# A change to a kernel

A Trainium2 kernel in Tile. Each change is traced through the code before it is run; then its result is given, and at the end why.

## The inputs

From the reference program:

~~~python
D_MODEL = 1024
BATCH = 1
SEQ = 2048
DEPTH = 1
D_INNER = D_MODEL
HEAD_DIM = 64
N_HEADS = D_INNER // HEAD_DIM
N_MIXERS = 2
GRID_W = 64
NA_ROWS = 8
NA_COLS = 16
NA_QBLOCK = 16
NA_KBLOCK = NA_QBLOCK + NA_COLS
DIL_PAIRS = ((128, 1), (512, 4), (2048, 16))
N_DIL_GROUPS = len(DIL_PAIRS)
RMS_EPS = 1e-6
NEG_INF = -1e30
kernel_name = "hybrid_natten_dilated_encoder"
_drawn_inputs = setup_inputs
def setup_inputs(seed: int = 0) -> dict:
    key = jax.random.key(seed)
    ks = jax.random.split(key, 10)
    f32 = jnp.float32
    n_in_a = 4 * D_INNER
    n_in_b = (3 * N_DIL_GROUPS + 1) * D_INNER
    return {
        "x": jax.random.normal(ks[0], (BATCH, SEQ, D_MODEL), f32),
        "norm_0": 1.0 + 0.02 * jax.random.normal(ks[1], (D_MODEL,), f32),
        "w_in_0": jax.random.normal(ks[2], (D_MODEL, n_in_a), f32) * D_MODEL ** -0.5,
        "rpb_0": 0.02 * jax.random.normal(ks[3], (N_HEADS, 2 * NA_ROWS - 1, 2 * NA_COLS - 1), f32),
        "w_out_0": jax.random.normal(ks[4], (D_INNER, D_MODEL), f32) * D_INNER ** -0.5,
        "norm_1": 1.0 + 0.02 * jax.random.normal(ks[5], (D_MODEL,), f32),
        "w_in_1": jax.random.normal(ks[6], (D_MODEL, n_in_b), f32) * D_MODEL ** -0.5,
        "w_out_1": jax.random.normal(ks[7], (D_INNER, D_MODEL), f32) * D_INNER ** -0.5,
        "norm_f": 1.0 + 0.02 * jax.random.normal(ks[8], (D_MODEL,), f32),
    }
def setup_inputs(seed=0):
    import zlib
    import numpy as np
    out = dict(_drawn_inputs(seed))
    spreads = {}
    factors = {'norm_0': 8.0, 'rpb_0': 24.106, 'norm_f': 8.985}
    for name, (base, spread) in spreads.items():
        noise = np.random.default_rng([zlib.crc32(name.encode()), seed]).standard_normal(out[name].shape)
        drawn = base * np.exp(spread * noise) if base else spread * noise
        out[name] = __import__('jax').numpy.asarray(drawn.astype(out[name].dtype))
    for name, factor in factors.items():
        out[name] = (out[name] * factor).astype(out[name].dtype)
    return out
~~~

## The kernel

This version passes the check below. Parts that the changes do not touch are left out, as marked.

~~~python
from contextlib import ExitStack
import numpy as np
import concourse.bass as bass
import concourse.tile as tile
from concourse import mybir
from concourse._compat import with_exitstack
from concourse.masks import make_identity
F32 = mybir.dt.float32
F32R = mybir.dt.float32r
BF16 = mybir.dt.bfloat16
I32 = mybir.dt.int32
AF = mybir.ActivationFunctionType
OP = mybir.AluOpType
PSUM = bass.MemoryType.PSUM
DRAM = bass.MemoryType.DRAM
S, D, H, HD = 2048, 1024, 16, 64
ROWS, GW, KH, KW = 32, 64, 8, 16
NK = D // 128
NU = 4 * D // 256
NP = H // 2
RPB_ROWS, RPB_W = 26, 32
EPS = 1e-6
ROOT = (0.703952253, 2.38924456)
ROOT_K = 2 * (2 * ROOT[0]) ** 2
NF_SCALE = -2 * ROOT[0] * 0.375 * ROOT_K ** 2
NEG = -1e30
RES_BUFS, RES_EARLY = 3, 1
KEY_ROWS = [(0, 11), (4, 19), (12, 27), (20, 32)]
KEY_COLS = [(0, 24), (8, 40), (24, 56), (40, 64)]
ROW_TYPE = [0, 1, 1, 2]
COL_TYPE = [0, 1, 1, 2]
TYPE_ROWS = [(0, 11), (-4, 11), (-4, 8)]
TYPE_COLS = [(0, 24), (-8, 24), (-8, 16)]
MASK_N = [[(u1 - u0) * (v1 - v0) for v0, v1 in TYPE_COLS] for u0, u1 in TYPE_ROWS]
MASK_ALL = sum(sum(n) for n in MASK_N[:2])
LAST_ALL = sum(MASK_N[2])
KINDS = {"q": 0, "k": 4, "v": 8, "g": 12}
def mask_table():
    out = []
    for t, (u0, u1) in enumerate(TYPE_ROWS):
        T = (0, 1, 3)[t]
        for c, (v0, v1) in enumerate(TYPE_COLS):
            C = (0, 1, 3)[c]
# ... lines 44 to 51 left out
def strips(C):
    out = []
    for s in range(KEY_COLS[C][0] // 8, KEY_COLS[C][1] // 8):
        halves = [h for h in range(2) if abs(2 * C + h - s) <= 1]
        out.append((s, s - KEY_COLS[C][0] // 8, halves[0] * 64, len(halves) * 64))
    return out
@with_exitstack
def build(ctx, tc, x, xr, xt, wg, rpb, last, w_out, n0, nf, masks, out):
    nc = tc.nc
    ctx.enter_context(tc.manual_schedule())
    dram = ctx.enter_context(tc.tile_pool(name="dram", bufs=1, space=DRAM))
    qd = [dram.tile([128, S], F32, name=f"qd{p}") for p in range(NP)]
    kd = [dram.tile([128, S], F32, name=f"kd{p}") for p in range(NP)]
    sgd = [dram.tile([128, S], F32, name=f"sgd{p}") for p in range(NP)]
    vd = [dram.tile([4, S, 128], F32, name=f"vd{u}") for u in range(2)]
    ogd = [dram.tile([128, 4, NP, 128], F32, name=f"ogd{T}") for T in range(4)]
    def pool(name, bufs):
        p = ctx.enter_context(tc.tile_pool(name=name, bufs=bufs))
        return lambda shape, dt, nm: p.tile(shape, dt, name=nm, tag=name)
    one = ctx.enter_context(tc.tile_pool(name="one", bufs=1))
# ... lines 72 to 78 left out
    def vh(shape, dt, nm):
        if not vhalf:
            t = vp([128, 1024], dt, nm)
            vhalf.extend((t[:, :512], t[:, 512:]))
        return vhalf.pop(0)
# ... lines 84 to 89 left out
    def sixths():
        t = pt([128, 3072], F32R, "sixths")
        return [t[:, i * 512:i * 512 + 512] for i in range(6)]
# ... lines 93 to 95 left out
    tiny = ctx.enter_context(tc.tile_pool(name="tiny", bufs=6))
    banks = ctx.enter_context(tc.tile_pool(name="banks", bufs=8, space=PSUM))
    def bank(n, name):
        return banks.tile([128, n], F32, name=name, tag="bank")
# ... lines 100 to 104 left out
    ident = one.tile([128, 128], F32, name="ident")
    make_identity(nc, ident)
    ones = one.tile([128, 128], F32, name="ones")
    nc.vector.memset(ones, 1.0)
    onesr = one.tile([128, 128], F32R, name="onesr")
    rt = one.tile([128, 16], F32, name="rt")
    rth = one.tile([128, 8], F32, name="rth")
    g0 = one.tile([128, NK], F32, name="g0")
    accs = [one.tile([128, 512], F32, name=f"acc{i}") for i in range(2)]
    nc.scalar.dma_start(g0, n0)
    def rsqrt(y, m, n):
        h = tiny.tile([128, 8], I32, name="h")[:, :n]
        a = tiny.tile([128, 8], F32, name="a")[:, :n]
        nc.vector.tensor_scalar(h, m.bitcast(I32), 1, None, op0=OP.arith_shift_right)
        nc.vector.tensor_scalar(y.bitcast(I32), h, -1, 0x5F3759DF, op0=OP.mult, op1=OP.add)
        for _ in range(3):
            nc.vector.tensor_tensor(a, y, y, OP.mult)
            nc.vector.scalar_tensor_tensor(a, a, -0.5, m, op0=OP.mult, op1=OP.mult)
            nc.vector.scalar_tensor_tensor(y, a, 1.5, y, op0=OP.add, op1=OP.mult)
    MK = []
    def load_masks():
        MK.append(mkp([128, MASK_ALL], BF16, "mk"))
        nc.sync.dma_start(MK[0], masks)
# ... lines 128 to 131 left out
    def load_item(it):
        kind, a, b = it
        t = raws[it] = raw([128, 512], F32, "raw")
        asked_at[it] = now()
        if kind == "x":
            nc.sync.dma_start(t, xt[a * 128:(a + 1) * 128, b * 512:(b + 1) * 512])
        elif kind == "w":
            nc.sync.dma_start(t, wg[a[0], :, 512 * b:512 * b + 512])
        else:
            nc.sync.dma_start(t, w_out[a * 128:(a + 1) * 128, b * 512:(b + 1) * 512])
# ... lines 142 to 169 left out
    def square(t, half, tile_):
        c = t // 4
        if c not in rows:
            rows[c] = tiny.tile([128, 8], F32, name="ss")
        i = 2 * (t % 4) + half
        nc.scalar.activation(tile_, tile_, AF.Square, accum_out=rows[c][:, i:i + 1])
    def stats(c):
        ss = rows.pop(c)
        m = tiny.tile([128, 8], F32, name="m")[:, :4]
        nc.vector.tensor_tensor(m, ss[:, 0:8:2], ss[:, 1:8:2], OP.add)
        nc.vector.tensor_scalar(m, m, 1.0 / D, EPS, op0=OP.mult, op1=OP.add)
        rsqrt(rt[:, 4 * c:4 * c + 4], m, 4)
        if c < 2:
            nc.vector.tensor_scalar(rth[:, 4 * c:4 * c + 4], rt[:, 4 * c:4 * c + 4], 0.5, None, op0=OP.mult)
    dgs = {}
    def diagonal(c):
        dg = ev([128, 512], F32, "dg")
        for i in range(4):
            nc.vector.tensor_scalar(dg[:, i * 128:(i + 1) * 128], ident, rt[:, 4 * c + i:4 * c + i + 1], None,
                                    op0=OP.mult)
        dgs[c] = h, l = ev([128, 512], F32R, "dgh"), ev([128, 512], F32R, "dgl")
        nc.scalar.activation(h, dg, AF.Copy)
        nc.vector.tensor_tensor(l, dg, h.bitcast(F32), OP.subtract)
    def spread_rstd(c):
        p = bank(512, "prb")
        h, l = dgs.pop(c)
        nc.tensor.matmul(p, onesr, h, start=True, stop=False)
        nc.tensor.matmul(p, onesr, l, start=False, stop=True)
        rb[c] = rbp([128, 512], F32, "rb")
        if c < 2:
            nc.scalar.activation(lay("k", rb[c]), of("k", p), AF.Copy)
        else:
            nc.scalar.activation(rb[c], p, AF.Copy)
    def reorder_rstd(c):
        t = rbp([128, 512], F32, "rb")
        nc.scalar.activation(t.rearrange("p (s r c) -> p s r c", r=8, c=8),
                             rb[c].rearrange("p (r s c) -> p s r c", s=8, c=8), AF.Copy)
        rb[c] = t
    def units(k, j):
        return [KINDS[k] + j + i for i in range(2 if k == "v" else 1)]
# ... lines 210 to 213 left out
    for n, (k, j, ph, c) in enumerate(halves):
# ... lines 215 to 219 left out
    for n, (k, j, ph, c) in enumerate(halves):
# ... lines 221 to 226 left out
    AHEAD = 5
    clock = [0.0]
    runs = [0]
    def now():
        return clock[0] + 26 * runs[0]
# ... lines 232 to 237 left out
            def tiles_(a, b):
                return (a[0] // 2 * 2, a[1], b) if KINDS["v"] <= a[0] < KINDS["g"] else (*a, b)
# ... lines 240 to 246 left out
    def load_ahead():
        while state["loaded"] < min(len(items), state["used"] + AHEAD):
            load_item(items[state["loaded"]])
            state["loaded"] += 1
    quiet = [False]
    def consume(n, asked=False, turn=False):
        for _ in range(n):
            load_ahead()
            if attending[0] and not asked and not turn:
                return
            if state["used"] == len(items) or not may_use(items[state["used"]]):
                return
            if attending[0] and now() - asked_at[items[state["used"]]] < 36 and not asked:
                return
            it = items[state["used"]]
            state["used"] += 1
            use_item(it)
    def need(it):
        while it in items[state["used"]:]:
            before = state["used"]
            consume(1, True)
            assert state["used"] > before, (it, items[state["used"]])
    def of(kind, t):
        return t.rearrange("p (r c s) -> p r s c", c=8, s=8) if kind == "k" else t.rearrange("p (n s) -> p s n", s=8)
    def lay(kind, t):
        return t.rearrange("p (r s c) -> p r s c", s=8, c=8) if kind == "k" else t.rearrange("p (s n) -> p s n", s=8)
    later = []
    def store(key, lag, f):
        n = len(later)
        while n and later[n - 1][0] > clock[0] + lag:
            n -= 1
        later.insert(n, (clock[0] + lag, key, f))
    def due(n):
        clock[0] += n
        while later and later[0][0] <= clock[0]:
            later.pop(0)[2]()
    written = set()
    def must(*keys):
        assert all(k in written for k in keys), keys
        for n in range(len(later) - 1, -1, -1):
            if later[n][1] in keys:
                for _ in range(n + 1):
                    later.pop(0)[2]()
                break
    def evac(kind, hp, c, p, then):
        tmp = ev([128, 512], F32, "tmp")
        nc.vector.tensor_tensor(lay(kind, tmp), of(kind, p), lay(kind, rb[c]), OP.mult)
        then.append(lambda: give(kind, hp, c, tmp))
    def give(kind, hp, c, t, bank_=False):
        while sum(e[1][0] in "kqg" for e in later) > 1:
            later.pop(0)[2]()
        s = slice(c * 512, c * 512 + 512)
        written.add((kind, hp, c))
        to, at = (lambda o: lay(kind, o), of(kind, t)) if bank_ else (lambda o: o, t)
        if kind == "g":
            sg = ev([128, 512], F32, "sg")
            nc.scalar.activation(to(sg), at, AF.Tanh, scale=0.5)
            nc.vector.scalar_tensor_tensor(to(sg), to(sg), 1.0, at, op0=OP.add, op1=OP.mult)
            store(("g", hp, c), 12, lambda: nc.sync.dma_start(sgd[hp][:, s], sg))
            return
        if bank_:
            t = ev([128, 512], F32, kind)
            nc.scalar.activation(to(t), at, AF.Copy, scale=HD ** -0.5 if kind == "q" else 1.0)
        elif kind == "q":
            nc.scalar.activation(t, t, AF.Copy, scale=HD ** -0.5)
        store((kind, hp, c), 12, lambda: nc.sync.dma_start((qd if kind == "q" else kd)[hp][:, s], t))
    def group(w, a, c, n):
        p = bank(512, "pp")
        for k in range(NK):
            if k in (1, 4, 7):
                consume(1)
            b = 2 * a + k // 4
            cols = slice(k % 4 * 128, k % 4 * 128 + 128)
            need(("w", w, b))
            need(("x", k, c))
            nc.tensor.matmul(p, wh[w, b][:, cols], hh[k, c], start=(k == 0), stop=False)
            yield 1
            nc.tensor.matmul(p, wh[w, b][:, cols], hl[k, c], start=False, stop=False)
            yield 1
            nc.tensor.matmul(p, wl[w, b][:, cols], hh[k, c], start=False, stop=(k == NK - 1))
            if k % 4 == 3 and n == last_use["w", w]:
                freed.add((*w, b))
            yield 1
        return p
    def evac_v(u, t, p):
        v = ev([128, 512], F32, "v")
        nc.scalar.activation(v, p, AF.Copy, scale=rth[:, t:t + 1] if t < 8 else 0.5)
        dst = vd[u].rearrange("h n d -> n h d")[t * 128:t * 128 + 128]
        written.add(("v", u, t))
        store(("v", u, t), 8, lambda: nc.sync.dma_start(dst, v.rearrange("p (h d) -> p h d", h=4)))
    order7 = (1, 6, 2, 7, 5, 4, 3)
    uses = {1: ("A11", "B11"), 2: ("A12", "B21"), 3: ("S4", "B22"), 4: ("A22", "T4"),
            5: ("S1", "T1"), 6: ("S2", "T2"), 7: ("S3", "T3")}
    quarter = {"A11": 0, "A12": 1, "A21": 2, "A22": 3}
    def seven_products(us, c0, X1, also):
        seq = [(n, P) for n in range(len(us)) for P in order7]
        last = len(us) - 1
        A, F, B, U = {}, {}, {}, {}
        made = [0]
        def load_w(n, f):
            A[n, f] = raw([128, 512], F32, "raw")
            k, j = us[n]
            b = 512 * quarter[f]
            nc.sync.dma_start(A[n, f], wg[KINDS[k] + j, :, b:b + 512])
        def form(n, P):
            src = A[n, uses[P][0]]
            F[n, P] = t = wp([128, 2, 512], F32R, "f")
            nc.scalar.activation(t[:, 0], src, AF.Copy)
            nc.vector.tensor_tensor(t[:, 1], src, t[:, 0].bitcast(F32), OP.subtract)
        def sum_(n, f):
            a, b, o = {"S1": ("A21", "A22", OP.add), "S2": ("S1", "A11", OP.subtract),
                       "S3": ("A11", "A21", OP.subtract), "S4": ("A12", "S2", OP.subtract)}[f]
            A[n, f] = xp([128, 512], F32, "s") if f in ("S1", "S2") else A[n, {"S3": "A21", "S4": "A12"}[f]]
            nc.vector.tensor_tensor(A[n, f], A[n, a], A[n, b], o)
        def product(n, P):
            if P in (1, 6, 5):
                B[n, P] = bank(512, "pp")
                for Q in {1: (2,), 6: (7, 4), 5: (3,)}[P]:
                    B[n, Q] = B[n, P]
            x, t = X1[uses[P][1]], F.pop((n, P))
            for k in range(4):
                c = slice(k * 128, k * 128 + 128)
                for m in range(3):
                    nc.tensor.matmul(B[n, P], t[:, int(m == 2), c], x[k][int(m == 1)],
                                     start=P in (1, 6, 5) and k == 0 and m == 0, stop=k == 3 and m == 2,
                                     skip_group_check=True)
                    due(1)
        def keep(n):
            kind = us[n][0]
            U[n, 1] = ep([128, 512], F32, "p1")
            nc.scalar.activation(lay(kind, U[n, 1]), of(kind, B[n, 1]), AF.Copy)
        def add(n, i, P):
            kind = us[n][0]
            U[n, i] = xp([128, 512], F32, "u")
            nc.vector.tensor_tensor(lay(kind, U[n, i]), of(kind, B[n, P]), lay(kind, U[n, 1]), OP.add)
        def out_(n, a, c, P, u, then):
            kind, j = us[n]
            tmp = ev([128, 512], F32, "tmp")
            nc.vector.tensor_tensor(lay(kind, tmp), of(kind, B[n, P]), lay(kind, u), OP.add)
            if c0 == 0:
                nc.gpsimd.tensor_tensor(tmp, tmp, rb[c], OP.mult)
            then.append(lambda: give(kind, 2 * j + a, c, tmp))
        def ahead(i, lead=6):
            n, j = divmod(i, 7)
            if j == 5 and n + 2 <= last:
                for f in ("A21", "A22", "A11"):
                    load_w(n + 2, f)
            if j == 0 and n + 1 <= last:
                load_w(n + 1, "A12")
            while made[0] < len(seq) and made[0] <= i + lead:
                form(*seq[made[0]])
                made[0] += 1
            f = {0: "S1", 1: "S2", 2: "S3", 4: "S4"}.get(j)
            if f and n + 1 <= last:
                sum_(n + 1, f)
        def run():
            then = []
            for i, (n, P) in enumerate(seq):
                product(n, P)
                kind, j = us[n]
                now, then = then, []
                if P == 1:
                    keep(n)
                elif P == 6:
                    add(n, "2", 6)
                elif P == 2:
                    if c0 == 0:
                        evac(kind, 2 * j, c0, B[n, 2], then)
                    else:
                        then.append(lambda kind=kind, j=j, p=B[n, 2]: give(kind, 2 * j, c0, p, True))
                elif P == 7:
                    add(n, "3", 7)
                elif P == 5:
                    out_(n, 1, c0 + 1, 5, U[n, "3"], then)
                elif P == 4:
                    out_(n, 1, c0, 4, U[n, 1], then)
                elif P == 3:
                    out_(n, 0, c0 + 1, 3, U[n, "2"], then)
                for f in now:
                    f()
                ahead(i)
                also(n - last, i - 7 * n)
            for f in then:
                f()
        return ahead, run
    def gain(f, k):
        r = 4 * (int(f[1]) - 1) + k
        return g0[:, r:r + 1]
    def load_x(c0, f, k, to, cols=slice(0, 512)):
        r, c = int(f[1]) - 1, int(f[2]) - 1 + c0
        nc.sync.dma_start(to[:, cols], xt[(4 * r + k) * 128:(4 * r + k + 1) * 128, c * 512 + cols.start:c * 512 + cols.stop])
    def normed(f, c, k, t):
        nc.vector.scalar_tensor_tensor(t, t, gain(f, k), rb[c], op0=OP.mult, op1=OP.mult)
    def split_to(h, l, t, scale):
        if scale is None:
            nc.scalar.activation(h, t, AF.Copy)
            nc.vector.tensor_tensor(l, t, h.bitcast(F32), OP.subtract)
        else:
            nc.scalar.activation(h, t, AF.Copy, scale=scale)
            nc.vector.scalar_tensor_tensor(l, t, scale, h.bitcast(F32), op0=OP.mult, op1=OP.subtract)
    VR, W = {}, {}
    def load_v0(u, a, b, t=None, cols=slice(0, 512), by=nc.sync):
        key = u, a, b
        if key not in VR:
            VR[key] = t or raw([128, 512], F32, "raw")
        o = 512 * b
        by.dma_start(VR[key][:, cols], wg[KINDS["v"] + 2 * u + a, :, o + cols.start:o + cols.stop])
    def split_v(u, a, b, ks=(0, 1), by=None, fresh=True):
        t = VR[u, a, b].rearrange("p (k c) -> p k c", c=256)
        if ks[0] == 0 and (a == 0 if by is None else a == 1) and fresh:
            W[u, b] = wp([128, 2, 512], F32R, "wh"), wp([128, 2, 512], F32R, "wl")
        s, k = slice(a * 256, a * 256 + 256), slice(ks[0], ks[-1] + 1)
        h, l = W[u, b][0][:, k, s], W[u, b][1][:, k, s]
        if by is None:
            nc.scalar.activation(h, t[:, k], AF.Copy)
        else:
            by.tensor_copy(h, t[:, k])
        nc.vector.tensor_tensor(l, t[:, k], h.bitcast(F32), OP.subtract)
        if (a, ks[-1]) == (1, 1):
            for a in range(2):
                del VR[u, a, b]
    ps = {}
    def values_of(X1, u, ts, ks):
        for t in ts:
            if ks[0] == 0:
                ps[t] = bank(512, "pv")
        for k in ks:
            x = X1["B%d%d" % (k // 4 + 1, ts[0] // 4 % 2 + 1)][k % 4]
            h, l = W[u, k // 2][0][:, k % 2], W[u, k // 2][1][:, k % 2]
            for m, (a, b) in enumerate(((x[0], h), (x[0], l), (x[1], h))):
                for t in ts:
                    o = slice(t % 4 * 128, t % 4 * 128 + 128)
                    nc.tensor.matmul(ps[t], a[:, o], b, start=k == 0 and m == 0, stop=k == NK - 1 and m == 2)
                    due(1)
    def place_of(slot_):
        return slot_[0]([128, slot_[1]], F32R, "t")[:, :512] if isinstance(slot_, tuple) else slot_
    X2 = {}
    L2 = {}
    more_rows = {}
    def stage_one():
        us = [("k", j) for j in range(4)] + [(k, j) for j in range(4) for k in "qg"]
        X1 = {f: [(xs([128, 512], F32R, "h"), xs([128, 512], F32R, "l")) for _ in range(4)]
              for f in ("B12", "B11", "B21", "B22")}
        spot = mkp([128, 3, 512], F32, "spot")
        land = {f: [p([128, n], F32, "land")[:, :512] for _ in range(4)]
                for f, p, n in (("x22", xp, 512), ("x11", vh, 512))}
        land["x12"] = [kp([128, 960], F32, "land")[:, :512] for _ in range(2)] + [xp([128, 512], F32, "land") for _ in range(2)]
        sixth = sixths()
        land["x21"] = [spot[:, k] for k in range(3)] + [lp([128, 512], F32, "land")]
        slots = [(mp, 512)] * 8 + [(sp, 512)] * 2 + sixth[:2] + [(vh, 512)] * 4
        slots += sixth[2:] + [(mp, 512)] * 2 + [(qp, 512)] * 2
        def load(f, k):
            load_x(0, f, k, land[f][k])
        def split(f, t, k, scale=None):
            if f == "T1":
                X1.setdefault(f, []).append((xs([128, 512], F32R, "h"), xs([128, 512], F32R, "l")))
            elif f[0] == "T":
                X1.setdefault(f, []).append((place_of(slots.pop(0)), place_of(slots.pop(0))))
            split_to(*X1[f][k], t, scale and gain(scale, k))
        rows_in = {}
        def load_rows(*hs):
            for t, j in hs:
                rows_in[t, j] = mp([128, 512], F32, "row")
                nc.sync.dma_start(rows_in[t, j], xr[t * 128:t * 128 + 128, 512 * j:512 * j + 512])
        def square_rows(*hs):
            for t, j in hs:
                square(t, j, rows_in.pop((t, j)))
        def also(n, i):
            m = n + len(us) - 1
            if (m, i) == (4, 0):
                reorder_rstd(0)
# ... lines 518 to 545 left out
            if n == 0:
# ... lines 547 to 569 left out
                elif i in (4, 5):
                    for k in (0, 1) if i == 4 else (2, 3):
                        split_to(*X2["B21"][k], L2["x21"][k], None)
                    if i == 5:
                        split_v(0, 0, 2)
                        split_v(0, 1, 2)
        norms = {(-2, 3): ("x11", 0), (-2, 5): ("x11", 1), (-1, 0): ("x11", 2), (-1, 1): ("x11", 3),
                 (-1, 3): ("x21", 0), (-1, 4): ("x21", 1), (-1, 5): ("x21", 2), (-1, 6): ("x21", 3)}
        ahead, run = seven_products(us, 0, X1, also)
        parts_ = slice(0, 256), slice(256, 512)
        load_v0(0, 0, 0, cols=parts_[0], by=nc.scalar)
        load_x(0, "x11", 0, land["x11"][0], parts_[0])
        nc.scalar.activation(onesr, ones, AF.Copy)
        load_v0(0, 1, 0, cols=parts_[0])
        load_x(0, "x11", 0, land["x11"][0], parts_[1])
        load_v0(0, 0, 0, cols=parts_[1])
        load_v0(0, 1, 0, cols=parts_[1])
        load("x11", 1)
        for b in (1, 2, 3):
            for j in range(2):
# ... lines 590 to 597 left out
        halves_of = lambda c: [(4 * c + t, j) for t in range(4) for j in range(2)]
        load_rows(*halves_of(0)[:6])
        for k in range(4):
            load("x22", k)
        for k in range(NK):
            if k == 0:
                for h in range(2):
                    if h == 0:
                        split_v(0, 1, 0, (0,), nc.vector)
                    split_to(*(t[:, parts_[h]] for t in X1["B11"][0]), land["x11"][0][:, parts_[h]], gain("x11", 0))
                    if h == 0:
                        split_v(0, 0, 0, (0,), fresh=False)
                    values_of(X1, 0, (2 * h, 2 * h + 1), (0,))
                continue
            elif k == 1:
                split_v(0, 0, 0, (1,))
                split_v(0, 1, 0, (1,))
            elif k in (2, 3):
                split_v(0, 0, 1, (k - 2,))
                split_v(0, 1, 1, (k - 2,))
            elif k % 2 == 0:
                split_v(0, 0, k // 2)
                split_v(0, 1, k // 2)
            f = "x%d1" % (k // 4 + 1)
            split("B" + f[1:], land[f][k % 4], k % 4, f)
            values_of(X1, 0, (0, 1, 2, 3), (k,))
        for k in range(4):
            split("B12", land["x12"][k], k, "x12")
        square_rows(*halves_of(0)[:6])
        load_rows(*halves_of(0)[6:])
        for a, b in ((0, 0), (1, 0), (0, 1), (1, 1)):
            load_v0(1, a, b)
        values_of(X1, 0, (4, 5), range(4))
        for k in range(4):
            split("B22", land["x22"][k], k, "x22")
        square_rows(*halves_of(0)[6:])
        load_rows(*halves_of(1)[:4])
        values_of(X1, 0, (4, 5), range(4, 8))
        stats(0)
        for t in range(4):
            evac_v(0, t, ps[t])
        square_rows(*halves_of(1)[:4])
        load_rows(*halves_of(1)[4:])
        for a, b in ((0, 2), (1, 2), (0, 3), (1, 3)):
            load_v0(1, a, b, ev([128, 512], F32, "raw") if b == 3 else None)
        for b in range(4):
            values_of(X1, 0, (6, 7), (2 * b, 2 * b + 1))
            if b == 0:
                split_v(1, 0, 0)
# ... lines 647 to 649 left out
                for t in (4, 5):
                    evac_v(0, t, ps[t])
            else:
                split_v(1, 0, b)
                split_v(1, 1, b)
        for k in range(4):
            y = ev([128, 512], F32, "y")
            a, b, c = land["x11"][k], land["x12"][k], land["x22"][k]
            nc.scalar.activation(y, b, AF.Copy, scale=gain("x12", k))
            nc.vector.tensor_tensor(b, b, a, OP.subtract)
            nc.vector.scalar_tensor_tensor(c, c, gain("x22", k), y, op0=OP.mult, op1=OP.subtract)
            nc.vector.scalar_tensor_tensor(a, a, gain("x11", k), c, op0=OP.mult, op1=OP.add)
        for t in (6, 7):
            evac_v(0, t, ps[t])
        def tile_v(t, *do):
            values_of(X1, 1, (t,), range(NK))
            for f in do:
                f()
        def t4():
            for k in range(4):
                d = land["x21"][k]
                nc.vector.scalar_tensor_tensor(d, d, gain("x21", k), land["x11"][k], op0=OP.mult, op1=OP.subtract)
        def some(f, x, *ks):
            return lambda: [split(f, land[x][k], k) for k in ks]
        def slot(*is_):
            return lambda: [ahead(i, -1) for i in is_]
        def t1(*ks):
            return lambda: [split("T1", land["x12"][k], k, "x11") for k in ks]
        v = lambda t: lambda: evac_v(1, t, ps[t])
        tile_v(4, some("T2", "x11", 0, 1, 2, 3))
        tile_v(5, v(4), t4, slot(-9), some("T3", "x22", 0, 1))
        tile_v(6, v(5), some("T3", "x22", 2, 3), slot(-8, -7))
        tile_v(7, v(6), lambda: diagonal(0), some("T4", "x21", 0), slot(-6))
        tile_v(0, v(7), lambda: spread_rstd(0), some("T4", "x21", 1), lambda: diagonal(1))
        tile_v(1, v(0), lambda: spread_rstd(1), t1(0, 1, 2))
        tile_v(2, v(1), t1(3), some("T4", "x21", 2, 3))
        values_of(X1, 1, (3,), (0, 1))
        v(2)()
        ahead(-5)
        values_of(X1, 1, (3,), (2, 3))
        ahead(-4)
        ahead(-3)
        values_of(X1, 1, (3,), (4, 5))
        ahead(-2)
        values_of(X1, 1, (3,), (6, 7))
        ahead(-1)
        v(3)()
        run()
    def stage_two():
        x12, x11, x21 = L2["x12"], L2["x11"], L2["x21"]
        x22 = [xp([128, 512], F32, "land") for _ in range(4)]
        sixth = sixths()
        for k in range(4):
            load_x(2, "x22", k, x22[k])
        slots = {"T2": [(mp, 512)] * 8,
                 "T3": [(sp, 512)] * 2 + sixth[:5] + [(lp, 512)],
                 "T4": [(vh, 512)] * 4 + [(mp, 512)] * 2 + [sixth[5], (qp, 512)]}
        def also(n, i):
            if n == 0:
# ... lines 709 to 716 left out
                        f()
                if i in (1, 2, 3, 4):
                    consume(1)
                if i == 5:
                    consume(2)
                if i in (4, 5):
                    bias(0, 0, i - 4)
                if i == 3:
                    load_k(0, 0)()
                    load_q(0, 0)()
        ahead, run = seven_products(units_two, 2, X2, also)
        def pair(u, ts, *do):
            for b in range(4):
                values_of(X2, u, ts, (2 * b, 2 * b + 1))
                if b < len(do):
                    do[b]()
        def both(*fs):
            return lambda: [f() for f in fs]
        def block(f, x, *ks):
            def g():
                if f not in X2:
                    X2[f] = [(xs([128, 512], F32R, "h"), xs([128, 512], F32R, "l")) for _ in range(4)]
                for k in ks:
                    normed(f, 3, k, x[k])
                    split_to(*X2[f][k], x[k], None)
            return g
        def w(u, b):
            return lambda: [split_v(u, a, b) for a in range(2)]
        def lw(u, *bs):
            return lambda: [load_v0(u, a, b) for b in bs for a in range(2)]
        def v(u, *ts):
            return lambda: [evac_v(u, t, ps[t]) for t in ts]
        def t123(*ks):
            def g():
                for k in ks:
                    a, b, c = x11[k], x12[k], x22[k]
                    nc.vector.tensor_tensor(c, c, b, OP.subtract)
                    nc.vector.tensor_tensor(b, b, a, OP.subtract)
                    nc.vector.tensor_tensor(a, a, c, OP.add)
            return g
        def t4(*ks):
            def g():
                for k in ks:
                    nc.vector.tensor_tensor(x21[k], x21[k], x11[k], OP.subtract)
            return g
        def form(f, x, *ks):
            def g():
                for k in ks:
                    h, l = (place_of(a) for a in slots[f][2 * k:2 * k + 2])
                    X2.setdefault(f, []).append((h, l))
                    split_to(h, l, x[k], None)
            return g
        def t1(*ks):
            def g():
                for k in ks:
                    split_to(*X2["B12"][k], x12[k], None)
                X2["T1"] = X2["B12"]
            return g
        pair(0, (8, 9), both(w(0, 3), lambda: spread_rstd(3)), both(lw(1, 0), block("B12", x12, 0, 1)), block("B12", x12, 2, 3),
             block("B22", x22, 0, 1))
        pair(0, (10, 11), both(v(0, 8, 9), block("B22", x22, 2, 3)), t123(0), t123(1), lw(1, 1))
        pair(0, (12, 13), v(0, 10, 11), t123(2), t123(3), both(t4(0, 1, 2, 3), lw(1, 2)))
        pair(0, (14, 15), both(v(0, 12, 13), w(1, 0)), both(w(1, 1), lw(1, 3)), w(1, 2), w(1, 3))
        pair(1, (12,), v(0, 14, 15), form("T2", x11, 0), form("T2", x11, 1))
        pair(1, (13,), both(v(1, 12), form("T2", x11, 2)), form("T2", x11, 3))
        pair(1, (14,), both(v(1, 13), form("T3", x22, 0)), form("T3", x22, 1))
        pair(1, (15,), both(v(1, 14), lambda: ahead(-9, -1)), form("T3", x22, 2), form("T3", x22, 3))
        pair(1, (8,), both(v(1, 15), lambda: ahead(-8, -1)), t1(0), t1(1), lambda: ahead(-7, -1))
        pair(1, (9,), both(v(1, 8), t1(2)), t1(3), lambda: ahead(-6, -1), form("T4", x21, 0))
        pair(1, (10,), both(v(1, 9), form("T4", x21, 1)), form("T4", x21, 2), form("T4", x21, 3))
        pair(1, (11,), both(v(1, 10), lambda: ahead(-5)), lambda: ahead(-4), both(lambda: ahead(-3), lambda: ahead(-2)),
             both(lambda: ahead(-1), v(1, 11)))
        for k in range(4):
            hh[k, 2], hl[k, 2] = X2["B11"][k]
            hh[k, 3], hl[k, 3] = X2["B12"][k]
            hh[4 + k, 2], hl[4 + k, 2] = X2["B21"][k]
            hh[4 + k, 3], hl[4 + k, 3] = X2["B22"][k]
        run()
    def projections():
        for n, (kind, j, ph, c) in enumerate(halves):
            state["half"] = n
            w = (KINDS[kind] + j, ph)
            for a in range(2):
                if n == len(halves) - 5 and a == 0:
                    for k in range(RES_EARLY):
                        load_res(*turns_[k])
                if n == len(halves) - 1:
                    if a == 0:
                        load_og(0)
# ... lines 806 to 810 left out
                state["event"] = clock[0]
                give(kind, 2 * j + a, c, p, True)
            state["done_halves"] = n + 1
    KT, VT, QT, EM, SG, E = {}, {}, {}, {}, {}, {}
# ... lines 815 to 817 left out
    N = len(pairs)
    lastp = {T: p for p, T in order}
    def slot(T, p):
        return 7 if p == lastp[T] else p - (p > lastp[T])
    def width(C):
        return KEY_COLS[C][1] - KEY_COLS[C][0]
    def load_k(p, T):
        r0, r1 = KEY_ROWS[T]
        n = (r1 - r0) * GW
        must(*[("k", p, c) for c in range(r0 // 8, (r1 + 7) // 8)])
        def keys():
            t = kp([128, 960], F32, "kt")
            KT[p, T] = t.rearrange("p (r c) -> p r c", c=GW)
            nc.sync.dma_start(t[:, :n], kd[p][:, r0 * GW:r1 * GW])
        return keys
    def load_q(p, T):
        must(("q", p, T))
        def queries():
            QT[p, T] = qp([128, 512], F32, "q")
            nc.sync.dma_start(QT[p, T], qd[p][:, T * 512:T * 512 + 512])
        return queries
    def load_v(p, T):
        r0, r1 = KEY_ROWS[T]
        must(*[("v", p // 4, t) for t in range(r0 // 2, (r1 + 1) // 2)])
        rows = vd[p // 4][p % 4].rearrange("(k s) d -> k s d", s=8)[8 * r0:8 * r1]
        VT[p, T] = t = vp([128, 1024], F32, "vt").rearrange("p (s d) -> p s d", s=8)
        nc.sync.dma_start(t[:8 * (r1 - r0)], rows)
    def load_sg(p, T):
        must(("g", p, T))
        SG[p, T] = sp([128, 512], F32, "sgt")
        nc.sync.dma_start(SG[p, T], sgd[p][:, T * 512:T * 512 + 512])
    def load_e(p, ty, pool_=None, homes=None):
        r0, r1 = (4, 15) if ty == 0 else (0, 15)
        def rows(s):
            t = (homes[s] if homes else (pool_ or ep)([128, 512], F32, "e"))[:, :480]
            E[p, s] = t.rearrange("p (u v) -> p u v", v=32)
            nc.sync.dma_start(t[:, r0 * 32:r1 * 32], rpb[2 * p + s][:, r0 * 32:r1 * 32])
        return [lambda: rows(0), lambda: rows(1)]
    def bias(p, ty, cty):
        m0 = sum(sum(n) for n in MASK_N[:ty]) + sum(MASK_N[ty][:cty])
        (u0, u1), (v0, v1) = TYPE_ROWS[ty], TYPE_COLS[cty]
        n = MASK_N[ty][cty]
        sh = lambda a: a.rearrange("p (s u v) -> p s u v", u=u1 - u0, v=8)
        for s in range(2):
            t = mp([128, 512], F32, "em")[:, :n]
            EM[p, ty, cty, s] = t
            (nc.gpsimd if attending[0] or not s else nc.vector).tensor_tensor(
                sh(t), E[p, s][:, u0 + 4:u1 + 4, v0 + 8:v1 + 8].rearrange("p u (s v) -> p s u v", v=8), sh(MK[0][:, m0:m0 + n]), OP.add)
# ... lines 866 to 872 left out
        fs = []
        at = 0
# ... lines 875 to 880 left out
    X, PT, O, ST = {}, {}, {}, {}
    def scores(i, between=None):
# ... lines 883 to 894 left out
        ST[i] = st = tiny.tile([128, 12], F32, name="st")
        for j, (C, pst) in enumerate(got):
# ... lines 897 to 904 left out
            for s in range(2):
                o = 2 * j + s
                nc.scalar.activation(X[i, C][s], X[i, C][s], AF.Exp, bias=st[:, o:o + 1], scale=-1.0,
                                     accum_out=st[:, 4 + o:5 + o])
    def normalise(i, both=False, between=None):
        st = ST.pop(i)
        nc.vector.reciprocal(st[:, 8:12], st[:, 4:8])
        for j, C in enumerate(pairs[i][2]):
            if j and between:
                between()
            for s in range(2):
                o = 8 + 2 * j + s
                if both and j:
                    nc.scalar.activation(X[i, C][s], X[i, C][s], AF.Copy, scale=st[:, o:o + 1])
                else:
                    nc.gpsimd.tensor_scalar(X[i, C][s], X[i, C][s], st[:, o:o + 1], 1.0, op0=OP.mult, op1=OP.mult)
    def split(C):
        return [b for b in strips(C) if b[3] == 128], [b for b in strips(C) if b[3] == 64]
    def places(m):
        p, T = order[m]
        put, at = {}, [1024, 1024]
# ... lines 926 to 943 left out
        def copy(b):
            w = (512, 512, 384)[b]
            for h in range(2):
                (nc.vector.tensor_copy if h else lambda o, i_: nc.scalar.activation(o, i_, AF.Copy))(
                    t[:k, h, b * 512:b * 512 + w], banks_[b, h][:k, :w])
# ... lines 949 to 997 left out
            def keep():
                nc.sync.dma_start(ogd[T][:, :, slot(T, p)], og.rearrange("p (i q) -> p i q", i=4))
                written.add(("og", p, T))
                stored_at[p, T] = clock[0]
            def direct():
                t = lp([128, 512], F32R, "last")
                LAST[T] = h, l = t[:, :256], t[:, 256:]
                nc.scalar.activation(h, og[:, :256], AF.Copy)
                nc.vector.tensor_tensor(l, og[:, :256], h.bitcast(F32), OP.subtract)
# ... lines 1007 to 1010 left out
    def late_loads():
        for j in range(2):
            nc.sync.dma_start(accs[j], bass.AP(tensor=nf.tensor, offset=nf.offset + 512 * j,
                                               ap=[[0, 128], [1, 512]]))
            store(("nf", j), 36, lambda j=j: nc.scalar.activation(accs[j], accs[j], AF.Copy, scale=float(D) ** 0.5 * NF_SCALE))
        late["nf"] = accs
    RES, G, Y = {}, {}, {}
    tiles = S // 128
    def parts(n):
        T, i = divmod(n, 4)
        return NK - 1 if T == 3 and i < 2 else NK
    def og_ready(n):
        T = n // 4
        return all(("og", p, T) in written and clock[0] - stored_at[p, T] >= 12 for p in range(NP)
                   if slot(T, p) < parts(n))
    def whole(n):
        return parts(n) == NK or n // 4 in LAST
    def load_og(n):
        T, i = divmod(n, 4)
        must(*[("og", p, T) for p in range(NP) if slot(T, p) < parts(n)])
        G[n] = t = wp([128, NK, 128], F32, "ograw")
        nc.sync.dma_start(t[:, :parts(n)], ogd[T][:, i, :parts(n)])
    def load_res(n, j):
        RES[n, j] = rbp([128, 512], F32, "xr")
        nc.sync.dma_start(RES[n, j], x[n * 128:n * 128 + 128, 512 * j:512 * j + 512])
    def split_og(n):
        t = G[n]
        state["event"] = clock[0]
        h, l = wp([128, NK, 128], F32R, "gh"), wp([128, NK, 128], F32R, "gl")
        for j in range(2):
            s = slice(4 * j, min(4 * j + 4, parts(n)))
            nc.scalar.activation(h[:, s], t[:, s], AF.Copy)
            nc.vector.tensor_tensor(l[:, s], t[:, s], h[:, s].bitcast(F32), OP.subtract)
        G[n] = [(h[:, i], l[:, i]) for i in range(parts(n))]
        if parts(n) < NK:
            q = slice(n % 4 * 128, n % 4 * 128 + 128)
            G[n].append((LAST[n // 4][0][:, q], LAST[n // 4][1][:, q]))
    squared = [0]
    def add_rows(n, j, ps):
        xr = RES.pop((n, j))
        state["event"] = clock[0]
        if j == 0:
            Y[n] = [], tiny.tile([128, 8], F32, name="st3")
# ... lines 1054 to 1073 left out
        def square():
            nc.scalar.activation(xr, y, AF.Square, scale=0.5 ** 0.5, accum_out=st[:, j:j + 1])
            squared[0] += 1
        store(("y", n, j), 5, square)
    def finish(n):
        y, st = Y[n]
        h, r, a = st[:, 2:3], st[:, 3:4], st[:, 4:5]
        def root():
# ... lines 1082 to 1092 left out
            nc.vector.scalar_tensor_tensor(r, a, 5 / ROOT_K ** 2, r, op0=OP.add, op1=OP.mult)
        def scale():
            if n == tiles - 1:
                nc.scalar.activation(y[0], y[0], AF.Copy, scale=r)
                nc.vector.tensor_scalar(y[1], y[1], r, None, op0=OP.mult)
            else:
                for j in range(2):
                    nc.vector.scalar_tensor_tensor(y[j], y[j], r, late["nf"][j], op0=OP.mult, op1=OP.mult)
        def send():
            for j in range(2):
                (nc.scalar if n == tiles - 1 and j == 0 else nc.sync).dma_start(
                    out[n * 128:n * 128 + 128, 512 * j:512 * j + 512], y[j])
# ... lines 1105 to 1112 left out
    def run_roots(most=99):
        while roots and most and (roots[0][0] <= clock[0] or ended[0]):
            most -= 1
            _, n, root, scale, send = roots.pop(0)
            root()
            store(("y", n), 18, scale)
            store(("y", n), 36, send)
# ... lines 1120 to 1124 left out
    def rows_due():
        n = ready["split"]
        return (n < ready["loaded"] and "turn" in ready and place[n] <= ready["turn"] + 3 and now() - late["loaded_at"][n] >= 40 and whole(n) \
                and sum(1 if hasattr(g, "rearrange") else 2 for g in G.values()) <= 6)
    def split_rows():
        n = ready["split"]
        if rows_due():
            split_og(n)
            ready["split"] += 1
            return True
    def outputs():
        loaded_at = late["loaded_at"] = {0: -1e9, 1: -1e9}
        def more_rows():
            load_res(*turns_[ready["res"]])
            ready["res"] += 1
        def ahead(k, i=0):
            n = ready["loaded"]
            if n < tiles and place[n] <= k + 4 and og_ready(n):
                load_og(n)
                loaded_at[n] = now()
                ready["loaded"] += 1
            if ready["res"] < min(squared[0] + RES_BUFS, k + 3, len(turns_)):
                more_rows()
            n = ready["split"]
            ready["turn"] = k
            if ended[0] and n < ready["loaded"] and place[n] <= k + 2 and now() - loaded_at[n] >= 28 and whole(n):
                split_og(n)
                ready["split"] += 1
# ... lines 1153 to 1187 left out
    first = 16
# ... lines 1189 to 1198 left out
    def feed(n, calm=0):
        credit[0] += n
        while credit[0] > 0 or credit[0] > -calm_debt and clock[0] - state["event"] < calm:
# ... lines 1202 to 1213 left out
            due(got)
    def later_loads(fs, lag, step):
        for k, f in enumerate(fs):
            store(("load",), lag + k * step, f)
    def all_loads():
        while any(e[1][0] == "load" for e in later):
            later.pop(0)[2]()
    def next_sums(m):
        return next((n for n in range(m + 1, cycles) if order[n][1] < 2), None)
# ... lines 1223 to 1237 left out
    def tables(m, *ctys):
        p, T = order[m]
        for cty in ctys:
            bias(p, ROW_TYPE[T], cty)
# ... lines 1242 to 1245 left out
    for m in range(cycles + 1):
# ... lines 1247 to 1276 left out
        sums = next_sums(m) == m + 1
        if m:
            turns(m - 1)
            first_sums = m + 2 if m + 2 in pair_steps else m + 1 if sums and m + 1 not in pair_steps else None
            if first_sums:
                after = tiny.tile([128, 12], F32, name="st")
# ... lines 1283 to 1311 left out
def kernel(**inputs):
# ... lines 1313 to 1325 left out
    last, at = [], MASK_ALL
# ... lines 1327 to 1347 left out
    args = [nc.dram_tensor(f"in_{n}_dram", a.shape, mybir.dt.from_np(a.dtype), kind="ExternalInput").ap()
            for n, a in arrays.items()]
    args.append(nc.dram_tensor("out_0_dram", (S, D), F32, kind="ExternalOutput").ap())
# ... lines 1351 to 1356 left out
~~~

## The check

Each version is built for the chip and then run in the instruction-level simulator with its race detector on. The run must end, and the outputs must be finite and agree with the reference within bounds. A version can fail by a data race, a semaphore race, a deadlock, NaN or inf, wrong values, a read of memory that it has not written, or a refusal by the build. The simulator fills memory that was never written with NaN and refuses most reads of bytes that still belong to an earlier tile. Tile gives a tile its slot at its first write; tiles of one tag take their slots in the order in which the code first writes them, while other ready work may be reordered; a deadlock over slots is found when the kernel is built.

## Change 1, to the kernel above

~~~diff
--- before.py
+++ after.py
@@ -330,7 +330,10 @@
         return p
     def evac_v(u, t, p):
         v = ev([128, 512], F32, "v")
-        nc.scalar.activation(v, p, AF.Copy, scale=rth[:, t:t + 1] if t < 8 else 0.5)
+        scale = rth[:, t:t + 1] if t < 8 else 0.5
+        nc.scalar.activation(v, p[0] if isinstance(p, tuple) else p, AF.Copy, scale=scale)
+        if isinstance(p, tuple):
+            nc.vector.scalar_tensor_tensor(v, p[1], scale, v, op0=OP.mult, op1=OP.add)
         dst = vd[u].rearrange("h n d -> n h d")[t * 128:t * 128 + 128]
         written.add(("v", u, t))
         store(("v", u, t), 8, lambda: nc.sync.dma_start(dst, v.rearrange("p (h d) -> p h d", h=4)))
@@ -478,6 +481,18 @@
                     o = slice(t % 4 * 128, t % 4 * 128 + 128)
                     nc.tensor.matmul(ps[t], a[:, o], b, start=k == 0 and m == 0, stop=k == NK - 1 and m == 2)
                     due(1)
+    def values_halved(X1, u, t, ks):
+        if ks[0] == 0:
+            ps[t] = bank(512, "pv"), bank(512, "pw")
+        o = slice(t % 4 * 128, t % 4 * 128 + 128)
+        for k in ks:
+            x = X1["B%d%d" % (k // 4 + 1, t // 4 % 2 + 1)][k % 4]
+            h, l = W[u, k // 2][0][:, k % 2], W[u, k // 2][1][:, k % 2]
+            for m, (a, b) in enumerate(((x[0], h), (x[0], l), (x[1], h))):
+                for r in range(2):
+                    q = slice(64 * r, 64 * r + 64)
+                    nc.tensor.matmul(ps[t][r], a[q, o], b[q], start=k == 0 and m == 0, stop=k == NK - 1 and m == 2)
+                due(1)
     def place_of(slot_):
         return slot_[0]([128, slot_[1]], F32R, "t")[:, :512] if isinstance(slot_, tuple) else slot_
     X2 = {}
@@ -662,7 +677,7 @@
         for t in (6, 7):
             evac_v(0, t, ps[t])
         def tile_v(t, *do):
-            values_of(X1, 1, (t,), range(NK))
+            values_halved(X1, 1, t, range(NK))
             for f in do:
                 f()
         def t4():
@@ -683,15 +698,15 @@
         tile_v(0, v(7), lambda: spread_rstd(0), some("T4", "x21", 1), lambda: diagonal(1))
         tile_v(1, v(0), lambda: spread_rstd(1), t1(0, 1, 2))
         tile_v(2, v(1), t1(3), some("T4", "x21", 2, 3))
-        values_of(X1, 1, (3,), (0, 1))
+        values_halved(X1, 1, 3, (0, 1))
         v(2)()
         ahead(-5)
-        values_of(X1, 1, (3,), (2, 3))
+        values_halved(X1, 1, 3, (2, 3))
         ahead(-4)
         ahead(-3)
-        values_of(X1, 1, (3,), (4, 5))
+        values_halved(X1, 1, 3, (4, 5))
         ahead(-2)
-        values_of(X1, 1, (3,), (6, 7))
+        values_halved(X1, 1, 3, (6, 7))
         ahead(-1)
         v(3)()
         run()
@@ -726,10 +741,12 @@
                     load_q(0, 0)()
         ahead, run = seven_products(units_two, 2, X2, also)
         def pair(u, ts, *do):
-            for b in range(4):
-                values_of(X2, u, ts, (2 * b, 2 * b + 1))
-                if b < len(do):
-                    do[b]()
+            for n, t in enumerate(ts):
+                for b in range(4):
+                    values_halved(X2, u, t, (2 * b, 2 * b + 1))
+                    i = (4 * n + b) // len(ts)
+                    if (4 * n + b) % len(ts) == len(ts) - 1 and i < len(do):
+                        do[i]()
         def both(*fs):
             return lambda: [f() for f in fs]
         def block(f, x, *ks):
~~~

### Trace

1. The diff, hunk by hunk.
- `evac_v`: `p` may be a pair of banks; ScalarE writes `v` from `p[0]`, then a new VectorE `scalar_tensor_tensor` adds `p[1] * scale` into `v`.
- New `values_halved`: two tiles of tag "bank" per token tile; each matmul is cut into two of K=64, partitions 0:64 into `ps[t][0]`, 64:128 into `ps[t][1]`; one `due(1)` per pair.
- `tile_v` and the tile-3 tail of stage one call `values_halved`.
- `pair` in stage two runs its tiles one after another, and the `do` callbacks move.

2. Are the new matmul operands legal? `a[q, o]` is [64,128], `b[q]` is [64,512], both float32r, both starting at partition 0 for r=0 and 64 for r=1. The output is 128 partitions by 512 fp32, one bank, starting at partition 0. The Trainium skill, "TensorE: Matmul & The Clock Gate", states that the row tile follows the operands' start partition, at 0/32/64/96, so tiles (0,0) and (64,0) qualify. It names no limit on float32r with 64 rows.

3. Do the row tiles collide? The Trainium skill, "PSUM — Partial Sum Buffer", warns that different row tiles must not write one bank together. Within a tile, `bank(512, "pv"), bank(512, "pw")` are two live tiles, hence two banks. A slot reused by the other row tile is handed over only after the release that follows its evacuation read. A full-array matmul next to a halved one (`spread_rstd`, `product`) writes its own tile. Each bank gets `start` at k=0, m=0 and `stop` at k=7, m=2: 24 matmuls in one group, alone in the bank.

4. Is the sum the same? `ps[t][0] + ps[t][1]` covers all 128 contraction rows. `v = scale*p[0]`, then `v = p[1]*scale + v`. The VectorE instruction has one PSUM tensor input, one SBUF input, and a scalar that is `rth[:, t:t + 1]` (SBUF, partition 0, like `v`) or 0.5. Tile orders it after the activation on `v`, and the deferred store after both. Unit 0, t=0..7, still passes single banks through the `isinstance` branches.

5. PSUM slots in stage one, `bufs=8`. `tile_v(4)` takes 2 while `ps[6]`, `ps[7]` are already evacuated in code order. `tile_v(5)`: 4 live, then `v(4)` frees 2. `tile_v(0)`: tiles 7 and 0 hold 4, `v(7)` frees 2, `spread_rstd(0)` takes 1. The tail holds tiles 2 and 3, then `run()` begins after `v(3)()`. The peak of the halved part is 4 of 8.

6. The new schedule of `pair`. For two tiles, 4n+b runs 0..7, and callbacks fire on odd values: do[0] after (n=0,b=1), do[1] after (0,3), do[2] after (1,1), do[3] after (1,3). For one tile the modulus is 1, so do[b] fires after step b as before. The four two-tile calls are the ones to run by hand.

7. `pair(0, (8, 9), both(w(0, 3), ...), ...)`. Step b reads `W[u, k // 2]` with k=2b, 2b+1, so `W[0, b]`. Stage two's `W[0, 2]` is split in stage one's `also` at `i == 5`, and `W[0, 3]` by do[0] through `w(0, 3)`. do[0] now fires after b=1 of tile 8, and `W[0, 3]` is first read at b=3. The write precedes the read, so no stale stage-one `W[0, 3]` is picked up. Tiles 8 and 9 use "B11"/"B21" (8//4%2+1 = 1); the printed part of `also` writes `X2["B21"]`, and the rest, with "B11", is left out and runs before stage two in either version.

8. The blocks. do[1], do[2] write "B12" k=0..3 using `rb[3]` from `spread_rstd(3)` in do[0]; do[3] writes "B22" 0,1; do[0] of the next call writes "B22" 2,3. The first reader is tile 12 (12//4%2+1 = 2), a full call later. The callbacks keep their order among themselves: `t123(0..3)`, `t4`, then `form`, `t1`. `t123` changes the landing tiles `x11`, `x12`, `x22`, not `X2`, so matmuls are not affected.

9. `pair(0, (14, 15), both(v(0, 12, 13), w(1, 0)), both(w(1, 1), lw(1, 3)), w(1, 2), w(1, 3))`. These write keys `W[1, b]`, while tiles 14 and 15 read `W[0, b]`; no name that they read is overwritten. All of `W[1, *]` exists after (1,3), before `pair(1, (12,))`. `VR` for `w(1, 2)` was loaded by `lw(1, 2)`, for `w(1, 3)` by do[1].

10. Slots of the `wp` tag are the place where lifetimes changed. Each `W[u, b]` is two tiles. Old order in that call: after step b both tiles had finished with `W[0, b]`, and `w(1, b)` could take its slots, so 8 live tiles sufficed. New order: `w(1, 0)` comes after (14, b=1), and `W[0, 0]` is still to be read by tile 15 at b=0: 8 + 2 = 10 live. `w(1, 1)` after (14, b=3): all four `W[0, *]` still needed, 12 live. `w(1, 2)` after (15, b=1): `W[0, 0]`, `W[0, 1]` done, 4 + 6 = 10. The peak is 12.

11. What follows if `wp` has fewer than 12 slots? With 8 slots the ScalarE copy in `split_v(1, 0, 0)` waits for the release of `W[0, 0]`, which needs tile 15's matmuls at b=0. Do those depend on that copy? They read `X2` and `W[0, 0]`, and need two banks. Live banks then: tile 14 (2), tiles 12, 13 evacuated in do[0] before `w(1, 0)` in program order. So TensorE runs tile 15 without anything later from ScalarE or VectorE, `W[0, 0]` and `W[0, 1]` are released, and the splits proceed. No cycle forms on the engines even with 8 slots; the deferred store DMAs are not needed by tile 15.

12. The definition of `wp` is left out. The printed code bounds it from below: `split_og` is allowed while the count over `G` is `<= 6`, and `ahead` keeps `lead=6`, 7 forms ahead. More telling, stage one's `split_v(1, 0, b)` runs after step b of `values_of(X1, 0, (6, 7))`, which needs only 8. Under `tc.manual_schedule()` the allocation may be walked in strict program order, where a write with no free slot and a releasing read later in the code would be reported as a deadlock at build. `rows_due` lets 6 plus a split of 2, plus a load, be live, which suggests 8 to 10 slots, below 12.

13. PSUM in stage two: `v(0, 8, 9)` fires after (10, b=1): tiles 8, 9 hold 4, tile 10 holds 2, so 6; tile 11 follows the evacuation. Within 8. `pair(1, (11,))` ends with `v(1, 11)` after b=3.

14. Timing. `due(1)` is called once per (k, m) for each tile, the same count as before, so stores fire at like clock values and `ev` rotation is unchanged apart from moved callbacks.

15. Weighing. Operands, banks, sums and every name's first write check out. The remaining risk is the `wp` demand of step 10 rising to 12; step 11 shows the engine queues hold no cycle, since tile 15's matmuls depend on no instruction written after `w(1, 0)`, and ready work may be reordered across engines. The riskiest new access is the read of `W[0, 3]` at (8, b=3), closed by `both(w(0, 3), ...)` firing after (8, b=1). The forecast is a pass, with a slot deadlock at build or a refusal of the 64-row float32r matmul as the possible failures.

Verdict before the run: it passes the check (chance of passing: 62 in 100).

### Result

The version passed the check. It also gave the right result on a Trainium2 chip.

## Why change 1 passed

A near version failed with a data race:

~~~text
PsumBankConflict: PSUM bank conflict (core 0): PE WRITE(pv_271) and the earlier PE WRITE(pv_271) both use PSUM bank 7, partitions 0-31, and nothing orders them: the earlier instruction is PE instruction #17 and engine PE is only synchronized with PE instructions through #0. PSUM collision: two Tensor Engine matmuls from different row tiles (stationary operands at SBUF partitions 0 and 64, tiling mode 64x128) write the same PSUM bank quadrant (partitions 0-127 and 0-127) without ordering. The PE array runs different row tiles of one tiling mode concurrently; on trn2 this is NRT error 1004 (PSUM_COLLISION) at 4 or more fp32 columns per matmul and silently wrong sums at 1-2 columns.
[cut]
~~~

From that version to this one (the hunks that bear on the fault; 6 others are left out):

~~~diff
--- before.py
+++ after.py
@@ -331,5 +331,8 @@
     def evac_v(u, t, p):
         v = ev([128, 512], F32, "v")
-        nc.scalar.activation(v, p, AF.Copy, scale=rth[:, t:t + 1] if t < 8 else 0.5)
+        scale = rth[:, t:t + 1] if t < 8 else 0.5
+        nc.scalar.activation(v, p[0] if isinstance(p, tuple) else p, AF.Copy, scale=scale)
+        if isinstance(p, tuple):
+            nc.vector.scalar_tensor_tensor(v, p[1], scale, v, op0=OP.mult, op1=OP.add)
         dst = vd[u].rearrange("h n d -> n h d")[t * 128:t * 128 + 128]
         written.add(("v", u, t))
@@ -467,25 +470,28 @@
                 del VR[u, a, b]
     ps = {}
-    def two_halves(pa, pb, As, Bs, first, last):
-        for ph in range(2):
-            for i, ((a, am), (b, bm)) in enumerate(zip(As, Bs)):
-                for p, w, m, r in ((pa, a, am, 64 * ph), (pb, b, bm, 64 - 64 * ph)):
-                    nc.tensor.matmul(p, w[r:r + 64], m[r:r + 64], start=first and ph == 0 and i == 0,
-                                     stop=last and ph == 1 and i == len(As) - 1, skip_group_check=True)
-                    due(0.5)
-    def values_of(X1, u, ts, ks, grain=24):
-        if ks[0] == 0:
-            for t in ts:
+    def values_of(X1, u, ts, ks):
+        for t in ts:
+            if ks[0] == 0:
                 ps[t] = bank(512, "pv")
-        todo = []
         for k in ks:
             x = X1["B%d%d" % (k // 4 + 1, ts[0] // 4 % 2 + 1)][k % 4]
             h, l = W[u, k // 2][0][:, k % 2], W[u, k // 2][1][:, k % 2]
-            todo += [(x[0], h), (x[0], l), (x[1], h)]
-        for g in range(0, len(todo), grain):
-            for t in ts[::2]:
-                o = [slice(i % 4 * 128, i % 4 * 128 + 128) for i in (t, t + 1)]
-                two_halves(ps[t], ps[t + 1], *([(a[:, c], b) for a, b in todo[g:g + grain]] for c in o),
-                           first=ks[0] == 0 and g == 0, last=ks[-1] == NK - 1 and g + grain >= len(todo))
+            for m, (a, b) in enumerate(((x[0], h), (x[0], l), (x[1], h))):
+                for t in ts:
+                    o = slice(t % 4 * 128, t % 4 * 128 + 128)
+                    nc.tensor.matmul(ps[t], a[:, o], b, start=k == 0 and m == 0, stop=k == NK - 1 and m == 2)
+                    due(1)
+    def values_halved(X1, u, t, ks):
+        if ks[0] == 0:
+            ps[t] = bank(512, "pv"), bank(512, "pw")
+        o = slice(t % 4 * 128, t % 4 * 128 + 128)
+        for k in ks:
+            x = X1["B%d%d" % (k // 4 + 1, t // 4 % 2 + 1)][k % 4]
+            h, l = W[u, k // 2][0][:, k % 2], W[u, k // 2][1][:, k % 2]
+            for m, (a, b) in enumerate(((x[0], h), (x[0], l), (x[1], h))):
+                for r in range(2):
+                    q = slice(64 * r, 64 * r + 64)
+                    nc.tensor.matmul(ps[t][r], a[q, o], b[q], start=k == 0 and m == 0, stop=k == NK - 1 and m == 2)
+                due(1)
     def place_of(slot_):
         return slot_[0]([128, slot_[1]], F32R, "t")[:, :512] if isinstance(slot_, tuple) else slot_
~~~

The change cuts each value matmul of stage one's unit 1 and of stage two into two 64-row halves. The place most likely to break is the PSUM target of those halves. The Trainium skill, "PSUM — Partial Sum Buffer", states that different row tiles must not write one bank at the same time, and that software has to keep them apart. The line that keeps it right is `ps[t] = bank(512, "pv"), bank(512, "pw")`, with `ps[t][r]` as the output: rows 0:64 always write one bank, rows 64:128 the other. Each bank holds one group of 8 × 3 = 24 matmuls, and `evac_v` adds the two sums.

The near version kept one bank per token tile, `ps[t] = bank(512, "pv")`. In `two_halves`, `pa` is written with `r = 64 * ph`: from partition 0 at `ph` 0, from partition 64 at `ph` 1. Both row tiles thus write one bank with queue order only. The message reports this: two writes to `pv_271` in bank 7, stationary operands at partitions 0 and 64. In `two_halves` a tile's start partition changes only with `ph`, so the pair is a `ph` 0 and a `ph` 1 matmul of one tile. Message and skill page agree.

The passing version still has single-bank `ps[t]`, in `values_of`; there `a[:, o]` spans all 128 rows, so no second row tile exists. The chip run was also right.

The trace in hindsight. Step 3 decided it. Step 14 holds on a recount. Step 15 leaned on "ready work may be reordered", the rule stated in the check, whose reach under `tc.manual_schedule()` step 12 had left open. Step 12 miscounts: after product `i`, `ahead` has made the forms up to `i + 6`, so 6 are ahead, and 7 only with the one just used. Its "8 to 10 slots" was a guess on the left-out `wp`; step 7 rested on left-out lines of `also`. The pass settles the doubts: the 12 live `W` tiles of step 10 caused no slot deadlock, and the build accepted 64-row float32r matmuls.

To carry over. When a matmul is split along the contraction into row tiles (operands starting at partitions 0 and 64), follow each PSUM tile through all its writes and check that only one row tile ever writes it while live, unless a wait or an explicit drain orders the two row tiles' writes. Give each row tile its own bank and add the sums at evacuation.
